# A change to a kernel

A Trainium2 kernel in Tile. Each change is traced through the code before it is run; then its result is given, and at the end why.

## The inputs

From the reference program:

~~~python
D_MODEL = 1024
BATCH = 1
SEQ = 512
DEPTH = 2
RW_HEADS = 8
RW_HEAD_DIM = 64
RW_WIDTH = RW_HEADS * RW_HEAD_DIM
RW_DECAY_RANK = 64
RW_ICLR_RANK = 64
RW_GATE_RANK = 128
RW_COLS = 3 * RW_WIDTH + RW_DECAY_RANK + RW_ICLR_RANK + RW_GATE_RANK
RW_GN_EPS = 64e-5
RET_HEADS = 4
RET_QK_DIM = 64
RET_V_DIM = 128
RET_QK_WIDTH = RET_HEADS * RET_QK_DIM
RET_V_WIDTH = RET_HEADS * RET_V_DIM
RET_COLS = 2 * RET_QK_WIDTH + 2 * RET_V_WIDTH
RET_CHUNK = 128
ROPE_BASE = 10000.0
SG_GROUPS = 4
SG_CHUNK = 128
SG_WIDTH = 512
SG_GROUP_DIM = SG_WIDTH // SG_GROUPS
SG_COLS = 2 * SG_WIDTH
N_BRANCH = 3
BRANCH_WIDTH = 512
GATE_COLS = N_BRANCH * D_MODEL
IN_COLS = RW_COLS + RET_COLS + SG_COLS + GATE_COLS
D_FF = 2816
CONV_WIDTH = 3
EPS = 1e-6
kernel_name = "hybrid_rwkv7_retention_sgu_gated_merge"
~~~

The reference program's inputs, by name, type and shape:

~~~text
x: float32 [1, 512, 1024]
norm1_g: float32 [2, 1024]
w_in: float32 [2, 1024, 7424]
rw_mu: float32 [2, 1792]
rw_w0: float32 [2, 512]
rw_w_up: float32 [2, 64, 512]
rw_a0: float32 [2, 512]
rw_a_up: float32 [2, 64, 512]
rw_g_up: float32 [2, 128, 512]
rw_k_k: float32 [2, 512]
rw_k_a: float32 [2, 512]
rw_r_k: float32 [2, 8, 64]
rw_lnx_g: float32 [2, 8, 64]
rw_lnx_b: float32 [2, 8, 64]
sg_ln_g: float32 [2, 512]
sg_ln_b: float32 [2, 512]
sg_w_s: float32 [2, 4, 128, 128]
sg_b: float32 [2, 4, 128]
w_branch: float32 [2, 3, 512, 1024]
w_out: float32 [2, 1024, 1024]
norm2_g: float32 [2, 1024]
ffn_w_up: float32 [2, 1024, 5632]
ffn_conv_w: float32 [2, 3, 5632]
ffn_conv_b: float32 [2, 5632]
ffn_w_down: float32 [2, 2816, 1024]
final_g: float32 [1024]
~~~

## The kernel

This version passes the check below. Parts that the changes do not touch are left out, as marked.

~~~python
import math
from contextlib import ExitStack, nullcontext, suppress
import numpy as np
import concourse.bass as bass
from concourse import mybir
F32 = mybir.dt.float32
F32R = mybir.dt.float32r
AF = mybir.ActivationFunctionType
ALU = mybir.AluOpType
AX = mybir.AxisListType
ADD, SUB, MUL, POW, MAX = ALU.add, ALU.subtract, ALU.mult, ALU.pow, ALU.max
L = 2
D = 1024
S = 512
NC = 4
NFF = 22
DFF = 2816
RWC, RETC, SGC = 1792, 1536, 1024
NU, NR, NFP = 31, 16, 39
FIRST = (12, 4, 0, 8)
FILL = (36, 2, 1)
KEPT = 6
SEQ = "0 H 0 S 0 U S U S 0 S 0 0 S 2 2 Y 0 0 2 1 2 1 2 1 2 1 2 1 2 1 1 1"
NRAW = 3
RING = 4096
AHEAD = {None: 2, "p": 4, "r": 3, "f": 3, "u": 5, "q": 4}
DEEP = 6
EXP_HALF = math.exp(-0.5)
PC = {}
# ... lines 30 to 34 left out
NPC = _o
CC = {}
# ... lines 37 to 40 left out
NCC = _o
class Emit:
    def __init__(self, ctx, tc, a, plan=None):
# ... lines 44 to 47 left out
        tp = lambda n, b, **k: ctx.enter_context(tc.tile_pool(name=n, bufs=b, **k))
        self.pp = tp("pp", 6)
        self.cp = tp("cp", 1)
        self.wp = tp("wp", 2)
# ... lines 52 to 55 left out
        self.ps = tp("ps", 4, space=bass.MemoryType.PSUM)
        self.dp = tp("dp", 1, space=bass.MemoryType.DRAM)
        self.cnt = 0
    def nm(self, s):
        self.cnt += 1
        return f"{s}_{self.cnt}"
    def u(self, shape=(128, 512), dt=F32, n="u"):
        return self.up.tile(list(shape), dt, name=self.nm(n), tag="u")
    def acc(self, shape=(128, 512)):
        return self.pa.tile(list(shape), F32, name=self.nm("acc"), tag="acc")
    def sm(self, shape=(128, 512)):
        return self.ps.tile(list(shape), F32, name=self.nm("sm"), tag="sm")
    def small(self, shape, n="s", bufs=None):
        kw = {} if bufs is None else {"bufs": bufs}
        return self.sp.tile(list(shape), F32, name=self.nm(n), tag=n, **kw)
    def rw(self, shape, n, bufs):
        return self.rwp.tile(list(shape), F32, name=self.nm(n), tag=n, bufs=bufs)
    def r(self, shape=(128, 512), dt=F32, n="r"):
        return self.rg.tile(list(shape), dt, name=self.nm(n), tag="r")
    def unit(self, name, l, i, c0, n=512):
        at = len(self.used)
        self.used.append((name, l, i, c0, n, self.pool))
        if self.plan is None:
            self.load(self.used[at])
            self.part(self.used[at])
            return self.parts.pop()
        assert self.plan[at] == self.used[at]
        done = 0
        while self.npart < len(self.plan):
            u = self.plan[self.npart]
            if u[5] == "p" and done > 1 and self.npart > at:
                break
            done += 1
            if self.npart > at and (self.npart - at > AHEAD[u[5]] or u[5] == "f" and self.fp is None):
                break
            while self.nraw < len(self.plan) and self.nraw < self.npart + (DEEP if self.plan[self.nraw][5] == "q" else NRAW):
                self.load(self.plan[self.nraw])
            self.part(u)
        return self.parts.pop(0)
    def kept(self, i):
        if self.keep:
            self.tc.keep_in_program_order(i)
    def load(self, u):
        name, l, i, c0, n, _ = u
        raw = self.u(n="wr") if u[5] == "q" and self.nraw % 2 else self.wp.tile([128, 512], F32, name=self.nm("wr"), tag="wr", bufs=NRAW)
        src = self.tsum[(l, *i)] if name == "tsum" else self.a[name][l, i]
        with self.tc.high_priority():
            self.kept(self.nc.sync.dma_start(raw[:, :n], src[:, c0:c0 + n]))
        self.raws.append(raw)
        self.nraw += 1
    def part(self, u):
        raw, n, pool = self.raws.pop(0), u[4], u[5]
        self.turn = (self.turn + 1) % 5 if pool in ("p", "q") else 4
        if pool is None or self.turn < 3:
            hi, lo = [self.wp.tile([128, 512], F32R, name=self.nm(t), tag=t, bufs=3) for t in ("wh", "wl")]
        else:
            hi, lo = [{"f": self.f, "r": self.r, "u": self.u, "p": self.u, "q": self.u}[pool](dt=F32R, n=t) for t in ("sh", "sl")]
        with self.tc.high_priority() if pool in (None, "p", "q") else nullcontext():
            self.kept(self.nc.scalar.copy(hi[:, :n], raw[:, :n]))
            self.kept(self.nc.vector.tensor_tensor(lo[:, :n], raw[:, :n], hi[:, :n], op=SUB))
        self.parts.append((hi, lo))
        self.npart += 1
    def split(self, src, al=None):
        al = al or self.u
        hi, lo = al(dt=F32R, n="hi"), al(dt=F32R, n="lo")
        self.nc.scalar.copy(hi, src)
        self.nc.vector.tensor_tensor(lo, src, hi, op=SUB)
        return hi, lo
    def mm3(self, ps, w, x, start, stop, **kw):
        (wh, wl), (xh, xl) = w, x
        def mm(*x, **y):
            i = self.nc.tensor.matmul(*x, **y, **kw)
            if self.pin:
                self.tc.keep_in_program_order(i)
        mm(ps, wh, xl, start=start, stop=False)
        mm(ps, wh, xh, start=False, stop=False)
        mm(ps, wl, xh, start=False, stop=stop)
    def matF(self, ps, w, xs):
        for _ in self.matFg(ps, w, xs):
            pass
    def matFg(self, ps, w, xs):
        K = len(xs)
        for k0 in range(0, K, 4):
            nk = min(4, K - k0)
            hi, lo = self.unit(*w[:3], w[3] + k0 * 128, nk * 128)
            for j in range(nk):
                k = k0 + j
                sl = slice(j * 128, j * 128 + 128)
                self.mm3(ps, (hi[:, sl], lo[:, sl]), xs[k], k == 0, k == K - 1)
            yield
    def colF(self, l, idx):
        ps = self.acc()
        self.matF(ps, ("wall", l, idx, 0), self.h)
        return ps
    def supK(self, l, idx):
        pss = [self.acc() for _ in range(NC)]
        for k in range(8):
            w = self.unit("wall", l, idx + k // 2, k % 2 * 512)
            xh, xl = self.h[k]
            for c in range(NC):
                cs = slice(c * 128, c * 128 + 128)
                self.mm3(pss[c], (xh[:, cs], xl[:, cs]), w, k == 0, k == 7)
            if k < 7:
                yield
        return pss
    def supT(self, l, idx):
        w = [self.unit("wall", l, idx + k // 2, k % 2 * 512) for k in range(8)]
        for c in range(NC):
            ps = self.acc()
            for k in range(8):
                (wh, wl), (xh, xl) = w[k], self.h[k]
                xh, xl = xh[:, c * 128:c * 128 + 128], xl[:, c * 128:c * 128 + 128]
                self.mm3(ps, (xh, xl), (wh, wl), k == 0, k == 7)
            yield c, ps
    def norm_z(self, st, xj, gname):
        g = self.p(gname, len(st["z"]))
        hi, lo = self.u(dt=F32R, n="hi"), self.u(dt=F32R, n="lo")
        self.kept(self.nc.scalar.activation(hi, xj, AF.Copy, scale=g))
        self.kept(self.nc.vector.scalar_tensor_tensor(lo, xj, g, hi, op0=MUL, op1=SUB))
        st["z"].append((hi, lo))
    def norm_sq(self, st, xj):
        sq = self.u(n="sq")
        self.kept(self.nc.scalar.activation(sq, xj, AF.Square))
        if st["acc"] is not None:
            self.kept(self.nc.vector.tensor_tensor(sq, st["acc"], sq, op=ADD))
        st["acc"] = sq
    def turned(self, o, T, t, q):
        self.nc.vector.transpose(T.rearrange("p (f j d) -> p j f d", j=4, d=32), t.rearrange("p (j f d) -> p j f d", j=4, d=32))
        d = self.trip(T, q)
        for f in range(4):
            q.dma_start(o[32 * f:32 * f + 32, :].rearrange("d (a x) -> d a x", a=4), d[:, f * 128:f * 128 + 128].rearrange("(a d) x -> d a x", d=32))
    def trip(self, t, q):
        d = self.dp.tile([128, 512], F32, name=self.nm("tr"))
        q.dma_start(d, t)
        return d
    def sums(self, l):
        P, V, po = self.nc.gpsimd, self.nc.vector, self.tc.keep_in_program_order
        for q in range(NFF // 2):
            b = [self.pp.tile([128, 512], F32, name=self.nm("pre"), tag="pre") for _ in range(4)]
            for i, t in enumerate(b):
                po(P.dma_start(t, self.a["wdt"][l - 1, 2 * q + i // 2][:, i % 2 * 512:i % 2 * 512 + 512]))
            yield
            for p, o, x, op in ((7, 3, 1, SUB), (5, 1, 0, SUB), (6, 0, 3, ADD), (4, 2, 0, SUB)):
                po(V.tensor_tensor(b[o], b[o], b[x], op=op))
                self.tsum[l, q, p] = self.dp.tile([128, 512], F32, name=self.nm("ts"))
                po(P.dma_start(self.tsum[l, q, p], b[o]))
                if p == 5:
                    yield
            yield
    def presum(self, l, ok=True):
        if ok and l == L - 1:
            next(self.sum, None)
    def norm_new(self):
        return {"z": [], "acc": None}
    def norm_stats(self, st):
        nc = self.nc
        pt = self.sm((128, 4))
        for c in range(NC):
            self.tc.keep_in_program_order(nc.tensor.matmul(pt[:, c:c + 1], st["acc"][:, c * 128:c * 128 + 128], self.c("ones")[:, 0:1], start=True, stop=True))
        ms = self.small((128, 4), "ms")
        nc.vector.tensor_scalar(ms, pt, 1.0 / D, 1e-6, op0=MUL, op1=ADD)
        self.rsT = self.small((128, 4), "rs")
        nc.gpsimd.tensor_tensor(self.rsT, ms, self.c("mhalf")[:, 0:4], op=POW)
    def norm_rows(self):
        pb = self.sm()
        for c in range(NC):
            self.tc.keep_in_program_order(self.nc.tensor.transpose(pb[:, c * 128:c * 128 + 128], self.rsT[:, c:c + 1].to_broadcast([128, 128]), self.c("ident")))
        self.rsF = self.small((128, 512), "rsF", bufs=1)
        self.nc.scalar.copy(self.rsF, pb)
    def norm_bcast(self, st, cols):
        nc, po = self.nc, self.tc.keep_in_program_order
# ... lines 227 to 231 left out
        nc.scalar.activation(rms, pb, AF.Sqrt, scale=1.0 / D, bias=self.c("eps"))
        self.rsF = self.small((128, 512), "rsF", bufs=1)
        for c in range(NC):
            cs = slice(c * 128, c * 128 + 128)
            nc.vector.reciprocal(self.rsF[:, cs], rms[:, cs])
        if cols:
            t = self.u((128, 4, 4, 32), n="rst")
            nc.vector.transpose(t.rearrange("p c b r -> p (c b r)"), self.rsF)
            self.rsT = self.small((128, 4), "rs")
            for b in range(4):
                nc.gpsimd.tensor_copy(self.rsT[32 * b:32 * b + 32, :], t[32 * b:32 * b + 32, :, b, 0])
    def firstK(self, st):
        self.h, self.pin = st["z"], True
        pss = [self.acc() for _ in FIRST]
        for k in range(8):
            if k == 6:
                self.norm_stats(st)
            elif k == 7:
                self.norm_rows()
            hi, lo = self.unit("wk0", 0, k, 0)
            for i, ps in enumerate(pss):
                s = slice(i * 128, i * 128 + 128)
                self.mm3(ps, (hi[:, s], lo[:, s]), self.h[k], k == 0, k == 7)
        self.pin = False
        return pss
    def firstF(self, l, ids, st, at):
        self.h = st["z"]
        pss = [self.acc() for _ in ids]
        gs = [self.matFg(ps, ("wall", l, i, 0), self.h) for ps, i in zip(pss, ids)]
        self.pin = True
        for i, g in enumerate(gs + gs):
            if i == at:
                self.norm_bcast(st, l and ids[0] == 12)
            next(g)
        self.pin = False
        return pss
    def c(self, n):
        i = list(CC).index(n)
        end = list(CC.values())[i + 1] if i + 1 < len(CC) else NCC
        return self.con[:, CC[n]:end]
    def p(self, n, j):
        return self.pc[:, PC[n] + j:PC[n] + j + 1]
    def run(self):
        nc, tc, a, V = self.nc, self.tc, self.a, self.nc.vector
        self.con = self.cp.tile([128, NCC], F32, name="con")
        self.tsum = {}
        self.rst = self.cp.tile([128, 512], F32, name="rst")
        self.bonesR = self.cp.tile([128, 128], F32R, name="bonesR")
        self.ones = self.cp.tile([128, 128], F32R, name="ones")
        V.memset(self.rst, 1.0)
        wu = self.acc()
        for i in range(5):
            nc.tensor.matmul(wu[:, 0:256], self.rst[:, 0:128], self.rst[:, 256:512], start=True, stop=True)
        self.pc = self.sp.tile([128, 64], F32, name="g1", tag="g1", bufs=1)
        st = self.norm_new()
        xs = [self.u(n="x") for _ in range(8)]
        self.keep = True
        with tc.high_priority():
            tc.keep_in_program_order(nc.scalar.dma_start(self.pc[:, 0:8], a["pcols"][0][:, PC["n1"]:PC["n1"] + 8]))
            for j in range(8):
                tc.keep_in_program_order((nc.scalar if j in (1, 3) else nc.sync).dma_start(xs[j], a["xT"][:, j, :]))
                if self.plan and j in (0, 1, 2):
                    self.load(self.plan[self.nraw])
        tc.keep_in_program_order(nc.scalar.copy(self.small((128, 1), "ms"), self.rst[:, 0:1]))
        tc.keep_in_program_order(nc.scalar.copy(self.ones, self.rst[:, 0:128]))
        for step in "z0 w z1 w z2 w z3 s0 s1 w z4 s2 z5 s3 w c z6 s4 w z7 s5 s6 s7 w w".split():
            if step == "w":
                if self.plan:
                    if self.nraw == self.npart:
                        self.load(self.plan[self.nraw])
                    self.part(self.plan[self.npart])
            elif step == "c":
                g1 = self.pc
                self.load_pc(0)
                tc.keep_in_program_order(nc.scalar.dma_start(self.con, a["con"]))
                self.pc, g1 = g1, self.pc
            elif step[0] == "z":
                self.norm_z(st, xs[int(step[1])], "n1")
            else:
                self.norm_sq(st, xs[int(step[1])])
        self.keep, self.pc = False, g1
        xd = [a["xT"][:, j, :] for j in range(8)]
        for l in range(L):
            mg = self.mixer(l, st)
            st = self.norm_new()
            x = self.wout(l, mg, xd, st)
            st["sq"] = self.split(st["acc"])
            act = self.ffn_up(l, st, x if l == L - 1 else None)
            if l == L - 1:
                self.last(act)
            else:
                st = self.norm_new()
                x, xd = self.ffn_down(l, act, x, st)
                st["sq"] = self.split(st["acc"])
            self.rp.__exit__(None, None, None)
            self.fp = None
    def load_pc(self, l):
        self.pc = self.sp.tile([128, NPC], F32, name=self.nm("pc"), tag="pc")
        self.tc.keep_in_program_order(self.nc.scalar.dma_start(self.pc, self.a["pcols"][l]))
    def mixer(self, l, nst):
        self.pool = None
        with self.tc.tile_pool(name=f"rw{l}", bufs=1) as rp:
            self.rwp = rp
            self.filler = self.fillers(l)
            st = self.rwkv(l, nst)
        for _ in self.filler:
            pass
        self.rp = self.tc.tile_pool(name=f"ff{l}", bufs=NFP)
        self.fp = self.rp.__enter__()
        self.gup, self.bs, self.ws = self.f(n="gup"), self.f((128, 4, 128), n="bs"), self.f((128, 4, 128), n="ws")
        with self.tc.high_priority():
            self.nc.sync.dma_start(self.gup, self.a["gup"][l])
        self.nc.sync.dma_start(self.bs.rearrange("p g i -> p (g i)"), self.a["sgb"][l:l + 1, :].to_broadcast([128, 512]))
        self.nc.sync.dma_start(self.ws, self.a["sgw"][l])
        self.pool = "f"
        sg, out = self.sgu_v(l), self.rwkv_out(l, *st)
        self.nc.vector.tensor_tensor(self.ws, self.ws, self.c("le").unsqueeze(1).to_broadcast([128, 4, 128]), op=MUL)
        self.qk = []
        for c in range(NC):
            self.qk.append(self.f(n="qkT"))
            self.turned(self.qk[c], self.f(n="qkt"), self.ro[c], self.nc.sync)
        self.wsp = self.split(self.ws.rearrange("p g i -> p (g i)"), self.f)
        for step in (sg, sg, out, sg, None, out, sg, out, out):
            next(step) if step else self.sgu_bias()
        yrw, ysg, mg, out, m2 = self.yrw, [], [], [], 0
        self.pool = "r"
        rest = self.sgu_u(l, range(2, 4))
        rows = iter([(None, 0, (0, 1)), (0, 1), (1, 2, (2,)), (2, 3, (3,)), (3, None)])
        for step in SEQ.split():
            if step == "S":
                ysg += self.ret_row(*next(rows))
            elif step == "H":
                self.ret_heads()
            elif step == "U":
                next(rest), next(rest)
            elif step == "Y":
                yret = self.ret_out()
            elif step == "0":
                mg.append(self.merge(l, 0, len(mg), yrw))
            elif step == "2":
                mg[m2] = self.merge(l, 2, m2, ysg, mg[m2])
                m2 += 1
            else:
                out.append(self.split(self.merge(l, 1, len(out), yret, mg[len(out)], self.nc.vector), self.f))
        return out
    def fillers(self, l):
        yield from self.gates(l)
        yield from self.ret_proj(l)
        self.ug = []
        yield from self.sgu_u(l, range(2))
    def gates(self, l):
        self.gd = {}
        for br in range(3):
            for m in range(8):
                pg = self.acc()
                g = self.matFg(pg, ("wall", l, 34 + br * 8 + m, 0), self.h)
                next(g)
                yield
                next(g)
                t = self.u(n="gth")
                self.nc.vector.tensor_tensor(t, pg, self.rsF, op=MUL)
                self.nc.scalar.activation(t, t, AF.Tanh, scale=0.5)
                d = self.dp.tile([128, 512], F32, name=self.nm("gd"))
                self.nc.scalar.dma_start(d, t)
                self.gd[br, m] = d
                yield
    def fill(self, n, pin=False):
        self.pin = pin
        for _ in range(n):
            next(self.filler, None)
        self.pin = False
    def f(self, shape=(128, 512), dt=F32, n="a"):
        return self.fp.tile(list(shape), dt, name=self.nm(n), tag="a")
    def rwkv(self, l, nst):
        nc, V, A, a = self.nc, self.nc.vector, self.nc.scalar, self.a
        T, P = nc.tensor, nc.gpsimd
        q8 = lambda t: t.rearrange("p (c t) -> p c t", t=64)
# ... lines 409 to 419 left out
        po(V.tensor_scalar(nkk, pcol("kk", 4), -0.5, None, op0=MUL))
        n2, pr, sw = self.small((128, 4, 8), "n2"), self.small((128, 4, 16), "pr"), self.small((128, 4, 8), "sw")
        Ws = []
        for i in range(2):
            wua, s = self.u(n="wua"), self.u(dt=F32R, n="wus")
            self.tc.keep_in_program_order(nc.scalar.dma_start(wua, a["wua"][l, i]))
            A.copy(s, wua)
            Ws.append((wua, s))
        ready = dict(zip(FIRST, self.firstF(l, FIRST[:3], nst, 3) if l else self.firstK(nst)))
        for i, (wua, s) in enumerate(Ws):
            self.tc.keep_in_program_order(P.tensor_tensor(s[64:128, :], wua[64:128, :], s[64:128, :], op=SUB))
            Ws[i] = s
        def col(m):
            ps = ready.pop(m) if m in ready else self.colF(l, m)
            p = self.r(n="rwp")
            V.tensor_tensor(p, ps, self.rsF, op=MUL)
            t = self.r(n="rwc")
            A.activation(t, p, AF.Identity, scale=omu[:, m:m + 1])
            V.scalar_tensor_tensor(t[:, 1:], p[:, :511], self.p("mu", m), t[:, 1:], op0=MUL, op1=ADD)
            return t
        wa = col(12)
        Xs = []
        for i in range(2):
            x = self.u(n="wax")
            for h in range(2):
# ... lines 445 to 447 left out
                else:
                    P.tensor_copy(o, s)
            hi, lo = self.u(dt=F32R, n="hi"), self.u(dt=F32R, n="lo")
            A.copy(hi, x)
            P.tensor_tensor(lo, x, hi, op=SUB)
            Xs.append((hi, lo))
        GB = self.rwp.tile([128, 32, 128], F32, name=self.nm("GB"))
        F = self.rwp.tile([128, 4, 8], F32, name=self.nm("F"))
        xb, U, St = [self.rwp.tile([128, 4, 64], F32, name=self.nm(n)) for n in ("XB", "U", "S")]
# ... lines 457 to 459 left out
        def cols3(m):
            kc.append(col(4 + m))
            rc.append(col(m))
            Vf.append(col(8 + m))
        def prep(m):
            k, r, v = kc[m], rc[m], Vf[m]
            ms = slice(m * 128, m * 128 + 128)
            pL, pA = self.sm(), self.sm()
            for o, w, (xh, xl) in zip((pL, pA), Ws, Xs):
                T.matmul(o, w[:, ms], xl, start=True, stop=False)
                T.matmul(o, w[:, ms], xh, start=False, stop=True)
            x, y = [self.rw((128, 8, 128), n, 4) for n in ("X", "Y")]
            bk = self.rw((128, 8, 2, 64), "bk", 4)
            t1, t2, t3 = [self.rw((128, 2, 512), "cs", 3) for _ in range(3)]
            ld = t1[:, 0, :]
            cx = t1.rearrange("p a t -> p (a t)")[:, 504:1024].rearrange("p (c t) -> p c t", t=65)
# ... lines 476 to 517 left out
        def bonus(m):
            kp, r, v = kc[m], rc[m], Vf[m]
            V.scalar_tensor_tensor(kp, r, self.p("rk", m), kp, op0=MUL, op1=MUL)
            kh, kl = self.split(kp, self.r)
            pbn = self.sm()
            po(T.matmul(pbn, self.bonesR, kl, start=True, stop=False))
            po(T.matmul(pbn, self.bonesR, kh, start=False, stop=True))
            V.tensor_tensor(kp, v, pbn, op=MUL)
            bv.append(kp)
# ... lines 527 to 546 left out
        V.tensor_scalar(gd, gd, 0.5, 0.5, op0=MUL, op1=ADD)
        def turn(o, d, head):
            n = o.shape[1] // 2
            for h in range(2):
                for j in range(2):
                    r = 64 * head(h) + 32 * j
                    nc.sync.dma_start(o[r:r + 32, :].rearrange("d (e x) -> d e x", e=2), d[hv[h], j * n:j * n + n].rearrange("(e d) x -> d e x", d=32))
        def vturn(m):
            t, o = self.r(n="vT"), self.r(n="Vt")
            V.transpose(t.rearrange("p (j c d) -> p c j d", j=2, d=32), Vf[m].rearrange("p (c j d) -> p c j d", j=2, d=32))
            turn(o, self.trip(t, nc.sync), lambda h: 1 - h)
            Vf[m] = o
        def bturn(m, g):
            t, o = self.r(n="bkT"), self.r(n="bkS")
            V.transpose(t.rearrange("p (q c d) -> p c q d", c=4, d=32), BK[m][:, 4 * g:4 * g + 4].rearrange("p c a (e d) -> p c (a e) d", d=32))
            d = self.trip(t, nc.sync)
            for a in range(2):
                turn(o[:, 256 * a:256 * a + 256], d[:, 256 * a:256 * a + 256], lambda h: h ^ a)
            back.append((BK[m][:, 4 * g:4 * g + 4].rearrange("p c a (e d) -> p a c e d", d=32), o.rearrange("p (a e c d) -> p a c e d", a=2, e=2, d=32)))
# ... lines 566 to 573 left out
        n2 = n2.rearrange("p m c -> p (m c)")
# ... lines 575 to 577 left out
        def turns():
            for m in range(4):
                bturn(m, 0)
        self.solve(GB, n2, turns)
        yT, mh = [], [(m, h) for m in range(4) for h in range(2)]
        def mm(o, l, r, start=False):
            po(T.matmul(o, l, r, start=start, stop=True, skip_group_check=True))
# ... lines 585 to 588 left out
        Q = self.sm((128, 2, 4, 64))
        for m, h in mh:
            mm(Q[hv[h], 1, m, :], Y[m][hv[1 - h], 0, 0:64], vop(hv[1 - h], m, 0), m == 0)
        for c in range(8):
# ... lines 593 to 607 left out
            Q = self.sm((128, 2, 4, 64)) if c < 7 else None
# ... lines 609 to 656 left out
        nc, V, A, T, a = self.nc, self.nc.vector, self.nc.scalar, self.nc.tensor, self.a
# ... lines 658 to 671 left out
    def solve(self, G, n2, then):
        V, A, T = self.nc.vector, self.nc.scalar, self.nc.tensor
# ... lines 674 to 676 left out
        def diag(d):
            for i, R in enumerate(grp):
                g = G[R, :, 32 * (i % 2):32 * (i % 2) + 32]
                o, s = (d[R], g) if d is GD else (g, d[R])
                if i < 2:
                    A.copy(o, s)
                else:
                    self.nc.gpsimd.tensor_copy(o, s)
        GD = self.rw((128, 32, 32), "cs", 3)
# ... lines 686 to 688 left out
        NS = self.rw((128, 32, 32), "cs", 3)
        TS = self.rw((128, 32, 32), "cs", 3)
        TMP = self.rwp.tile([128, 288], F32, name=self.nm("TMP"))
# ... lines 692 to 696 left out
        V.tensor_tensor(NS, NS, nu.unsqueeze(1).to_broadcast([128, 32, 32]), op=MUL)
# ... lines 698 to 703 left out
        V.tensor_tensor(TS, TS, nu.unsqueeze(2).to_broadcast([128, 32, 32]), op=MUL)
        TD = self.rw((128, 32, 32), "cs", 3)
        for e in (slice(0, 16), slice(16, 32)):
            V.transpose(TD[:, :, e].rearrange("p u s -> p s u"), TS[:, :, e].rearrange("p t s -> p s t"))
        TT = self.rw((128, 32, 32), "cs", 3)
# ... lines 709 to 733 left out
    def ret_proj(self, l):
        nc, V, A, a = self.nc, self.nc.vector, self.nc.scalar, self.a
# ... lines 736 to 745 left out
        self.ro, self.vt, self.yg, self.R, self.Rc, self.sc = [], [], [], None, None, None
        qs = [self.u(n="qs") for _ in pss]
        for c, ps in enumerate(pss):
            A.activation(qs[c], ps, AF.Identity, scale=self.rsT[:, c:c + 1])
        yield
        rot, pss = self.rotate(l, qs, tabs), []
        del qs
        for i, out in ((18, self.vt), (22, self.yg)):
            g = self.supK(l, i)
            while True:
                try:
                    next(g)
                except StopIteration as e:
                    pss = e.value
                    break
                next(rot, None)
                yield
            for c, ps in enumerate(pss):
                t = self.u(n="vt")
                A.activation(t, ps, AF.Identity, scale=self.rsT[:, c:c + 1])
# ... lines 766 to 769 left out
                out.append(t)
            yield
    def tabs(self, l, c):
        t = [self.u((128, 2, 256), n="tab") for _ in range(2)]
        for i in range(2):
            self.nc.gpsimd.dma_start(t[i], self.a["rot"][:, i, c:c + 2, :])
        return t
    def rotate(self, l, qs, tabs):
        nc, V, a, po = self.nc, self.nc.vector, self.a, self.tc.keep_in_program_order
        for c in range(NC):
            s = qs.pop(0)
            tab = tabs[c // 2]
            src = s.rearrange("p (h e d) -> p h e d", e=2, d=32)
            Cc, Ss = [t[:, c % 2, :].rearrange("p (h d) -> p h d", d=32) for t in tab]
            o = self.u(n="ro")
            ov = o.rearrange("p (h e d) -> p h e d", e=2, d=32)
            b = self.u((128, 8, 2, 32), n="rb_")
            po(V.tensor_tensor(ov, src, Cc.unsqueeze(2).to_broadcast([128, 8, 2, 32]), op=MUL))
            po(V.tensor_tensor(b[:, :, 0, :], src[:, :, 1, :], Ss, op=MUL))
            yield
            po(V.tensor_tensor(b[:, :, 1, :], src[:, :, 0, :], Ss, op=MUL))
            po(V.tensor_tensor(ov[:, :, 0, :], ov[:, :, 0, :], b[:, :, 0, :], op=SUB))
            po(V.tensor_tensor(ov[:, :, 1, :], ov[:, :, 1, :], b[:, :, 1, :], op=ADD))
            self.ro.append(o)
            yield
    def ret_heads(self):
        A, V = self.nc.scalar, self.nc.vector
        self.qF, self.kF = [], []
        for c in range(NC):
            t = self.r((128, 4, 4, 32), n="qF")
            A.copy(t, self.qk[c].rearrange("p (a j d) -> p j a d", j=4, d=32))
            t = t.rearrange("p j a d -> p j (a d)")
            self.qF.append(t[:, 0:2])
            self.kF.append(t[:, 2:4])
        del self.qk
        self.kd = []
        for c in range(NC - 1):
            kd = self.r((128, 4, 64), n="kd")
            V.tensor_tensor(kd, self.ro[c][:, 256:512].rearrange("p (h d) -> p h d", d=64),
                            self.c("kdec").unsqueeze(2).to_broadcast([128, 4, 64]), op=MUL)
            self.kd.append(kd)
    def ret_row(self, read, score, gates=()):
        nc, V, A, T, po = self.nc, self.nc.vector, self.nc.scalar, self.nc.tensor, self.tc.keep_in_program_order
        hv = [slice(0, 64), slice(64, 128)]
        out = [self.sgu_out(g) for g in gates]
        R, X, hd = self.R, [self.sm((128, 4, 128)) for _ in range(2)], [(j, h) for j in range(2) for h in range(2)]
        new = [True, True]
        def mm(h, i, lhsT, rhs, stop=True):
            po(T.matmul(X[h][:, i, :], lhsT, rhs, start=new[h], stop=stop, skip_group_check=True))
            new[h] = False
        if read is not None:
            v, g = self.vt[read], self.yg[read]
            for j, h in hd:
                i = 2 * j + h
                mm(h, j, self.sc[:, j, h, :], v[:, 128 * i:128 * i + 128], read == 0)
            for j, h in hd if read else ():
                mm(h, j, self.qF[read][hv[h], j, :], self.Rc[hv[h], j, :])
        if score is not None:
            for j, h in hd:
                mm(h, 2 + j, self.kF[score][hv[h], j, :], self.qF[score][hv[h], j, :])
        if read is not None:
            y = self.u((128, 2, 2, 128), n="ry")
            for h in range(2):
                A.copy(y[:, :, h, :], X[h][:, 0:2, :])
        if score is not None:
            sc = self.u((128, 2, 2, 128), n="sc")
            rm = self.c("rmask").rearrange("p (j h i) -> p j h i", h=2, i=128)
            for h in range(2):
                V.tensor_tensor(sc[:, :, h, :], X[h][:, 2:4, :], rm[:, :, h, :], op=MUL)
            self.sc, self.Rc = sc, R
            if score < NC - 1:
                kd, v = self.kd.pop(0), self.vt[score]
                pk = self.sm((128, 2, 128))
# ... lines 843 to 847 left out
                    if score == 0:
                        V.tensor_copy(Rn[:, j, :], pk[:, j, :])
                    else:
                        V.scalar_tensor_tensor(Rn[:, j, :], R[:, j, :], self.c("rdec")[:, j:j + 1], pk[:, j, :], op0=MUL, op1=ADD)
                self.R = Rn
        if read is not None:
            y = y.rearrange("p j h e -> p (j h) e")
            sq = self.u((128, 4, 128), n="rsq")
            A.activation(sq, y, AF.Square)
            ss = self.small((128, 4), "rss")
            V.tensor_reduce(ss, sq, axis=AX.X, op=ADD)
            V.tensor_scalar(ss, ss, 4.0 / 128, 4e-6, op0=MUL, op1=ADD)
            rr = self.small((128, 4), "rrr")
            nc.gpsimd.tensor_tensor(rr, ss, self.c("mhalf")[:, 0:4], op=POW)
            for i in range(4):
                o = g[:, 128 * i:128 * i + 128]
                V.scalar_tensor_tensor(o, y[:, i, :], rr[:, i:i + 1], o, op0=MUL, op1=MUL)
        return out
    def ret_out(self):
        out = []
        for h in range(4):
            pt = self.sm()
            for c in range(NC):
                self.tc.keep_in_program_order(self.nc.tensor.transpose(pt[:, c * 128:c * 128 + 128], self.yg[c][:, h * 128:h * 128 + 128], self.c("ident")))
            out.append(self.split(pt, self.f))
        return out
    def sgu_v(self, l):
        nc, V, A, a = self.nc, self.nc.vector, self.nc.scalar, self.a
        self.vg = []
        for c, ps in self.supT(l, 30):
            v = self.r(n="sgv")
            A.activation(v, ps, AF.Gelu, scale=self.rsT[:, c:c + 1])
            st = self.small((128, 6), "bst")
            V.bn_stats(st, v)
            mv = self.small((128, 2), "bmv")
            V.bn_aggr(mv, st)
            ve = self.small((128, 1), "bve")
            V.tensor_scalar(ve, mv[:, 1:2], 1e-6, None, op0=ADD)
            rs = self.small((128, 1), "brs")
            nc.gpsimd.tensor_tensor(rs, ve, self.c("mhalf")[:, 0:1], op=POW)
            V.tensor_scalar(v, v, mv[:, 0:1], rs[:, 0:1], op0=SUB, op1=MUL)
            self.vg.append(v)
            yield
    def sgu_u(self, l, gs):
        for g in gs:
            pu = self.acc()
            f = self.matFg(pu, ("wall", l, 26 + g, 0), self.h)
            next(f)
            yield
            next(f)
            ug = self.u(n="sgu")
            self.nc.vector.tensor_tensor(ug, pu, self.rsF, op=MUL)
            self.nc.scalar.activation(ug, ug, AF.Gelu)
            self.ug.append(ug)
            yield
    def sgu_bias(self):
        nc, V = self.nc, self.nc.vector
        bs = self.bs
        pb = self.sm((128, 4, 128))
        for i in (1, 0):
            nc.tensor.matmul(pb, self.ones, self.wsp[i], start=i == 1, stop=i == 0)
        for g in range(4):
            V.scalar_tensor_tensor(bs[:, g, :], pb[:, g, :], self.p("sb", g), bs[:, g, :], op0=MUL, op1=ADD)
    def sgu_out(self, g):
        V, T = self.nc.vector, self.nc.tensor
        pm = self.sm((128, 4, 128))
        for c in range(NC):
            self.tc.keep_in_program_order(T.matmul(pm[:, c, :], self.vg[c][:, g * 128:g * 128 + 128], self.ws[:, g, :], start=True, stop=True))
        t = self.u((128, 4, 128), n="sgm")
        V.scalar_tensor_tensor(t, pm, self.p("sg", g), self.bs[:, g, :].unsqueeze(1).to_broadcast([128, 4, 128]), op0=MUL, op1=ADD)
        t2 = t.rearrange("p c i -> p (c i)")
        V.tensor_tensor(t2, t2, self.ug[g], op=MUL)
        return self.split(t2, self.f)
    def merge(self, l, br, m, y, sum=None, add=None):
        nc = self.nc
        t = self.f(n="gth")
        nc.gpsimd.dma_start(t, self.gd[br, m])
        ps = self.acc()
        self.matF(ps, ("wall", l, 58 + br * 4 + m // 2, m % 2 * 512), y)
        nc.vector.scalar_tensor_tensor(t, t, 1.0, ps, op0=ADD, op1=MUL)
        if sum is None:
            return t
        (add or nc.gpsimd).tensor_tensor(sum, sum, t, op=ADD)
        return sum
    def wout(self, l, mg, xd, st):
        nc, V = self.nc, self.nc.vector
        out = []
        for m in range(8):
            xi = self.u(n="xi")
            nc.sync.dma_start(xi, xd[m])
            ps = self.acc()
            self.matF(ps, ("wall", l, 70 + m, 0), mg)
            V.scalar_tensor_tensor(xi, ps, 0.5, xi, op0=MUL, op1=ADD)
            out.append(xi)
            self.norm_z(st, xi, "n2")
            self.norm_sq(st, xi)
        return out
    def ffn_up(self, l, st, x):
        nc, V, A = self.nc, self.nc.vector, self.nc.scalar
        nt = [0]
        self.xt = []
        def at(**kw):
            nt[0] += 1
            return (self.f if nt[0] <= NFP else self.r)(dt=F32R, n="ah")
        act, pair = [], []
        first = self.firstF(l, (78, 79, 80), st, 3)
        self.sum = self.sums(l)
        self.presum(l)
        for i in range(NFF):
            if x and i % 2 == 1 and i < 17:
                o = self.r(n="xt")
                self.turned(o, self.r(n="xT"), x[i // 2], nc.gpsimd)
                self.xt.append(o.rearrange("p (a c d) -> p c a d", c=4, d=32))
            cs = []
            self.keep = l == L - 1 and i > 1
            for j in (i, NFF + i):
                ps = first.pop(0) if first else self.colF(l, 78 + 2 * i + (j >= NFF))
                if pair:
                    act.append(self.halves(*pair, i // 2 - 1, at))
                    pair = []
                u = self.u(n="fu")
                V.tensor_tensor(u, ps, self.rsF, op=MUL)
                t = self.u(n="cv")
                A.activation(t, u, AF.Identity, scale=self.p("cw2", j), bias=self.p("cb", j))
                V.scalar_tensor_tensor(t[:, 1:], u[:, :511], self.p("cw1", j), t[:, 1:], op0=MUL, op1=ADD)
                V.scalar_tensor_tensor(t[:, 2:], u[:, :510], self.p("cw0", j), t[:, 2:], op0=MUL, op1=ADD)
                cs.append(t)
                self.presum(l, i < NFF - 2 and (i % 2 or j > i))
            g, v = cs
            th = self.u(n="fth")
            A.activation(th, g, AF.Silu)
            V.scalar_tensor_tensor(th, th, 2.0, v, op0=MUL, op1=MUL)
            if l < L - 1:
                act.append(self.split(th, at))
            elif i % 2 == 0:
                even = th
            else:
                pair = [even, th]
        self.keep = False
        if pair:
            act.append(self.halves(*pair, NFF // 2 - 1, at))
        return act
    def halves(self, a, b, q, at):
        V, P, h = self.nc.vector, self.nc.gpsimd, [slice(0, 256), slice(256, 512)]
        s, d = [self.wp.tile([128, 512], F32, name=self.nm(t), tag=t, bufs=3) for t in ("wh", "wl")]
        ab = self.dp.tile([128, 512], F32, name=self.nm("ab"))
        if q % 2 == 0:
            self.s4 = self.dp.tile([128, 512], F32, name=self.nm("s4"))
        P.dma_start(ab[:, h[0]], a[:, h[0]])
        P.dma_start(ab[:, h[1]], b[:, h[0]])
        V.tensor_tensor(s[:, h[0]], a[:, h[1]], b[:, h[1]], op=ADD)
        V.tensor_tensor(s[:, h[1]], s[:, h[0]], a[:, h[0]], op=SUB)
        V.tensor_tensor(d[:, h[0]], b[:, h[0]], s[:, h[1]], op=SUB)
        P.dma_start(self.s4[:, h[q % 2]], d[:, h[0]])
        V.tensor_tensor(d[:, h[1]], a[:, h[0]], a[:, h[1]], op=SUB)
        t = hi, lo = at(), at()
        for o, x in ((h[0], d[:, h[1]]), (h[1], b[:, h[1]])):
            self.nc.scalar.copy(hi[:, o], x)
            V.tensor_tensor(lo[:, o], x, hi[:, o], op=SUB)
        return self.split(s, at), t, ab, self.s4
    def ffn_down(self, l, act, x, st):
        nc, V = self.nc, self.nc.vector
        self.load_pc(l + 1)
        xd = []
        for m in range(8):
            ps = self.acc()
            self.matF(ps, ("wdn", l, m, 0), act)
            V.scalar_tensor_tensor(x[m], ps, 0.5, x[m], op0=MUL, op1=ADD)
            self.norm_z(st, x[m], "n1")
            self.norm_sq(st, x[m])
            d = self.dp.tile([128, 512], F32, name=self.nm("xd"))
            nc.gpsimd.dma_start(d, x[m])
            xd.append(d)
        return x, xd
    def last(self, act):
        nc, V, A, P, po = self.nc, self.nc.vector, self.nc.scalar, self.nc.gpsimd, self.tc.keep_in_program_order
        Q, H = NFF // 2, [slice(0, 512), slice(512, 1024)]
        fg = [self.u(n="fg") for _ in range(2)]
        ss, bias = self.small((128, NC), "fss", 1), self.small((128, NC), "fbi", 1)
        self.pin = True
        def unit(p, q):
            if p > 3:
                return self.unit("tsum", L - 1, (q, p), 0)
            return self.unit("wdt", 0, 2 * q + (p > 1), 512 * (p == 3))
        def prod(ps, x, at, r, w, first, end, **kw):
            cs = slice(at + 128 * r, at + 128 * r + 128)
            self.mm3(ps, (x[0][:, cs], x[1][:, cs]), w, first, end, **kw)
        def fetch(src, n):
            o = self.u(n="sp")
            po(nc.sync.dma_start(o[:, :n], src[:, :n]))
            return o, n
        def both(o, n):
            hi, lo = self.f(dt=F32R, n="hi"), self.f(dt=F32R, n="lo")
            po(A.copy(hi[:, :n], o[:, :n]))
            po(V.tensor_tensor(lo[:, :n], o[:, :n], hi[:, :n], op=SUB))
            return hi, lo
        def side(i):
            if i % 4 == 1 and i // 4 < Q:
                raws.append(fetch(act[i // 4][2], 512))
            if i % 8 == 3 and i // 8 < 5:
                raws.append(fetch(act[i // 4 + 1][3], 512))
            if i == 42:
                raws.append(fetch(act[Q - 1][3], 256))
            if i >= 8 and i % 4 == 0:
                ab.append(both(*raws.pop(0)))
            if i >= 10 and i % 8 == 2 and len(s4) < 5:
                s4.append(both(*raws.pop(0)))
        def half(ps):
            t = self.u(n="e")
            po(A.activation(t, ps, AF.Copy, scale=0.5))
            return t
        def addx(ps, h, c):
            y = self.r(n="v")
            for j in range(4):
                v = lambda t: t[:, 128 * j:128 * j + 128].rearrange("p (a d) -> p a d", d=32)
                x = self.xt[4 * h + j][:, c]
                V.scalar_tensor_tensor(v(y), v(ps), 0.5, x, op0=MUL, op1=ADD)
            return y
        def plus(y, ps, z):
            return V.scalar_tensor_tensor(y, ps, 0.5, z, op0=MUL, op1=ADD)
        def square(y, s):
            return A.activation(self.u(n="sq")[:, 0:y.shape[1]], y, AF.Square, accum_out=s)
        def factor(s, b):
            rs = self.small((128, 1), "frs", 4)
            po(A.activation(rs, s, AF.Sqrt, scale=1.0 / D, bias=b))
            po(V.reciprocal(rs, rs))
            return rs
        pss = {p: [(self.acc if p in (7, 5) else self.sm)() for _ in range(2)] for p in (7, 5, 6, 4)}
        self.pool, ab, s4, e1, f0, raws, n = "q", [], [], [], [], [], 0
        for q in range(Q):
            self.keep = q > 1
            s, t = act[q][:2]
            for p in (7, 5, 6, 4) if q < Q - 1 else (6, 7, 5, 4):
                w = unit(p, q)
                side(n)
                n += 1
                x, at = {7: (t, 0), 5: (s, 0), 6: (s, 256), 4: (t, 256)}[p]
                for r in range(2):
                    prod(pss[p][r], x, at, r, w, q == 0, q == Q - 1)
                if q == Q - 1 and p in (6, 7):
                    for r in range(2):
                        (e1 if p == 6 else f0).append(half(pss[p][r]))
            if 0 < q < 3:
                self.presum(L - 1)
            if q == 1:
                for h in range(2):
                    nc.gpsimd.dma_start(fg[h], self.a["fgr"][:, H[h]].to_broadcast([128, 512]))
        out = {1: pss[6], 2: [self.acc() for _ in range(2)], 3: [self.acc() for _ in range(2)]}
        def go(p, q, r, w):
            x, at = {1: lambda: (ab[q], 0), 2: lambda: (ab[q], 256), 3: lambda: (s4[q // 2], q % 2 * 256)}[p]()
            prod(out[p][r], x, at, r, w, q == 0 and p > 1, q == Q - 1, skip_group_check=p == 1)
        v = {}
        for q in range(Q):
            w = unit(1, q)
            if q == 0:
                ab.append(both(*raws.pop(0)))
# ... lines 1104 to 1109 left out
            if q < 2:
                v[2, q], v[3, q] = addx(pss[5][q], 1, 2 + q), addx(pss[5][q], 1, q)
            elif q < 4:
                v[1, q - 2] = addx(pss[4][q - 2], 0, q)
            elif q < 6:
                y, r = e1[q - 4], q - 4
# ... lines 1116 to 1190 left out
_INV_FREQ = [float.fromhex(s) for s in (
# ... lines 1192 to 1218 left out
    cs = np.stack([np.cos(ang.astype(np.float64)), np.sin(ang.astype(np.float64))], 0)
# ... lines 1220 to 1224 left out
def _chunks(w):
    K, N = w.shape
    return w.reshape(K // 128, 128, N // 128, 128).transpose(2, 1, 0, 3).reshape(N // 128, 128, K)
def _tblock(w):
    return w.reshape(4, 2, 128, 512).transpose(0, 2, 1, 3).reshape(4, 128, 1024)
def _cols(v):
    return v.reshape(-1, 128).T
def _layout(i):
    wall, pcols = [], []
# ... lines 1234 to 1252 left out
        pcols.append(np.concatenate([_cols(c[n]) for n in PC], 1))
# ... lines 1254 to 1266 left out
def kernel(**inputs):
# ... lines 1268 to 1272 left out
    for last in (False, True):
        nc = _bacc.Bacc("TRN2", target_bir_lowering=False, num_devices=1, dynamic_dma_scratch_size=RING)
        args = {n: nc.dram_tensor(n, v.shape, F32, kind="ExternalInput").ap() for n, v in arrays.items()}
        args["out"] = nc.dram_tensor("out", (NC, 128, D), F32, kind="ExternalOutput").ap()
# ... lines 1277 to 1286 left out
~~~

## The check

Each version is built for the chip and then run in the instruction-level simulator with its race detector on. The run must end, and the outputs must be finite and agree with the reference within bounds. A version can fail by a data race, a semaphore race, a deadlock, NaN or inf, wrong values, a read of memory that it has not written, or a refusal by the build. The simulator fills memory that was never written with NaN and refuses most reads of bytes that still belong to an earlier tile. Tile gives a tile its slot at its first write; tiles of one tag take their slots in the order in which the code first writes them, while other ready work may be reordered; a deadlock over slots is found when the kernel is built.

## Change 1, to the kernel above

~~~diff
--- before.py
+++ after.py
@@ -159,14 +159,19 @@
                 yield
         return pss
     def supT(self, l, idx):
-        w = [self.unit("wall", l, idx + k // 2, k % 2 * 512) for k in range(8)]
-        for c in range(NC):
-            ps = self.acc()
+        w = []
+        for cs in ((0, 1), (2, 3)):
+            pss = [self.acc() for _ in cs]
             for k in range(8):
-                (wh, wl), (xh, xl) = w[k], self.h[k]
-                xh, xl = xh[:, c * 128:c * 128 + 128], xl[:, c * 128:c * 128 + 128]
-                self.mm3(ps, (xh, xl), (wh, wl), k == 0, k == 7)
-            yield c, ps
+                if len(w) == k:
+                    w.append(self.unit("wall", l, idx + k // 2, k % 2 * 512))
+                xh, xl = self.h[k]
+                for ps, c in zip(pss, cs):
+                    self.mm3(ps, (xh[:, c * 128:c * 128 + 128], xl[:, c * 128:c * 128 + 128]), w[k], k == 0, k == 7)
+                if cs[0] and k in (2, 5):
+                    yield None, None
+            for c in cs:
+                yield c, pss[c % 2]
     def norm_z(self, st, xj, gname):
         g = self.p(gname, len(st["z"]))
         hi, lo = self.u(dt=F32R, n="hi"), self.u(dt=F32R, n="lo")
@@ -316,7 +321,7 @@
             st = self.norm_new()
             x = self.wout(l, mg, xd, st)
             st["sq"] = self.split(st["acc"])
-            act = self.ffn_up(l, st, x if l == L - 1 else None)
+            act = self.ffn_up(l, st, x)
             if l == L - 1:
                 self.last(act)
             else:
@@ -349,9 +354,9 @@
         self.qk = []
         for c in range(NC):
             self.qk.append(self.f(n="qkT"))
-            self.turned(self.qk[c], self.f(n="qkt"), self.ro[c], self.nc.sync)
+            self.turned(self.qk[c], self.f(n="qkt"), self.ro[c], self.nc.gpsimd)
         self.wsp = self.split(self.ws.rearrange("p g i -> p (g i)"), self.f)
-        for step in (sg, sg, out, sg, None, out, sg, out, out):
+        for step in (sg, sg, out, sg, out, sg, None, out, sg, out, sg):
             next(step) if step else self.sgu_bias()
         yrw, ysg, mg, out, m2 = self.yrw, [], [], [], 0
         self.pool = "r"
@@ -875,6 +880,9 @@
         nc, V, A, a = self.nc, self.nc.vector, self.nc.scalar, self.a
         self.vg = []
         for c, ps in self.supT(l, 30):
+            if ps is None:
+                yield
+                continue
             v = self.r(n="sgv")
             A.activation(v, ps, AF.Gelu, scale=self.rsT[:, c:c + 1])
             st = self.small((128, 6), "bst")
@@ -948,13 +956,15 @@
         self.xt = []
         def at(**kw):
             nt[0] += 1
-            return (self.f if nt[0] <= NFP else self.r)(dt=F32R, n="ah")
+            own = (self.u if 12 < nt[0] <= 28 else self.f) if l == L - 1 else self.f
+            return (own if nt[0] < 4 * (NFF // 2) else self.r)(dt=F32R, n="ah")
         act, pair = [], []
         first = self.firstF(l, (78, 79, 80), st, 3)
         self.sum = self.sums(l)
         self.presum(l)
+        zn = []
         for i in range(NFF):
-            if x and i % 2 == 1 and i < 17:
+            if l == L - 1 and i % 2 == 1 and i < 17:
                 o = self.r(n="xt")
                 self.turned(o, self.r(n="xT"), x[i // 2], nc.gpsimd)
                 self.xt.append(o.rearrange("p (a c d) -> p c a d", c=4, d=32))
@@ -965,8 +975,15 @@
                 if pair:
                     act.append(self.halves(*pair, i // 2 - 1, at))
                     pair = []
-                u = self.u(n="fu")
-                V.tensor_tensor(u, ps, self.rsF, op=MUL)
+                if l < L - 1 or 2 * i + (j > i) < 10:
+                    u = self.u(n="fu")
+                    V.tensor_tensor(u, ps, self.rsF, op=MUL)
+                    if l == L - 1 and not first:
+                        zn.append(self.renorm(x[len(zn)], len(zn)))
+                        if len(zn) == 8:
+                            self.h = zn
+                else:
+                    u = ps
                 t = self.u(n="cv")
                 A.activation(t, u, AF.Identity, scale=self.p("cw2", j), bias=self.p("cb", j))
                 V.scalar_tensor_tensor(t[:, 1:], u[:, :511], self.p("cw1", j), t[:, 1:], op0=MUL, op1=ADD)
@@ -987,6 +1004,10 @@
         if pair:
             act.append(self.halves(*pair, NFF // 2 - 1, at))
         return act
+    def renorm(self, x, k):
+        t = self.r(n="zt")
+        self.nc.vector.scalar_tensor_tensor(t, x, self.p("n2", k), self.rsF, op0=MUL, op1=MUL)
+        return self.split(t, self.f)
     def halves(self, a, b, q, at):
         V, P, h = self.nc.vector, self.nc.gpsimd, [slice(0, 256), slice(256, 512)]
         s, d = [self.wp.tile([128, 512], F32, name=self.nm(t), tag=t, bufs=3) for t in ("wh", "wl")]
~~~

### Trace

1. The hunks in order.
- `supT`: two passes of two token blocks. Two `acc` PSUM tiles are open at a time, the weight units are appended on the first pass, and there are two extra `yield None, None`.
- `run`: `ffn_up` gets `x` on both layers.
- `mixer`: `turned` for `qkT` goes on the gpsimd queue (tag "a" tiles, DRAM tiles). The step tuple gets two more `sg`.
- `sgu_v`: passes the None yields on.
- `ffn_up.at`: new choice among tags "a" (`self.f`), "u" and "r" for the split activations.
- `ffn_up`: the `xt` condition becomes `l == L - 1`. On layer 1 columns 2 to 9 build `zn`, and from column 10 `u = ps`.
- `renorm`: new; one "r" tile and two "a" tiles per call.

2. Does the generator count match? `supT` pass (0,1) has `cs[0]` = 0, so it gives no None and yields c=0, c=1. Pass (2,3) yields None after k=2 and k=5, then c=2, c=3. That is six yields. The tuple `(sg, sg, out, sg, out, sg, None, out, sg, out, sg)` holds six `sg` and four `out`, so four `vg` tiles exist and no StopIteration arises.

3. Are the PSUM groups sound? On pass (2,3) `pss[c % 2]` gives index 0 for c=2 and 1 for c=3, matching `zip(pss, cs)`. Each group starts at k=0 and stops at k=7 in its own `acc` tile, so one group's first matmul does not clear another's bits; the Trainium skill's PSUM page makes that clearing per bank and quadrant. Two `acc` tiles stay open across the second and third `out` steps. The bodies of `rwkv_out` and the `pa` bufs are left out, so nothing is claimed about how many `out` needs.

4. Do the units keep order? At the first `next(sg)`, `len(w) == k` holds for k=0..7, so all eight units are drawn there, as before. On pass (2,3) `len(w)` is 8 and none is drawn. With pool "f", `part` sets `turn` to 4 and takes hi and lo from `self.f`: 16 tiles. The latest of their last reads are the k=7 matmuls of pass (2,3), emitted at the fifth `sg`. Before that, tag "a" holds at most gup, bs, ws (3), qkT (4), wsp (2), units (16) and, if each `out` splits once into "a", 6: a total of 31, plus up to 4 passing `qkt`. That is 35 against `NFP` = 39. Whatever the hidden part adds is not known.

5. Is `turned` on gpsimd legal? It is a plain fp32 copy SBUF to DRAM and back, neither a transposing DMA nor a PSUM access. The second DMA reads what the first wrote, and the Trainium skill's DMA page says the queue does not order these; the dependency on tile `d` supplies the wait. The same helper is called on gpsimd for `xt` with the same shapes. This closes.

6. `at` on layer 0, by hand. `own` is `self.f` since `l == L - 1` is false. The return is `own if nt[0] < 4 * (NFF // 2) else self.r`, and 4 * 11 = 44. For each i, `act.append(self.split(th, at))` calls `at` twice, so `nt` runs 1 to 44. Trip i=0 takes "a" tiles 1, 2; i=10 takes 21, 22; i=19 takes 39, 40; i=21 takes 43 from "a" and 44 from "r". Tag "a" is asked for 43 tiles. The removed test was `nt[0] <= NFP`, which stopped at 39.

7. How many slots has tag "a"? `self.rp = self.tc.tile_pool(name=f"ff{l}", bufs=NFP)` with `NR, NFP = ..., 16, 39` gives 39, and `f` passes no `bufs` override. The diff does not change `NFP`. So activation tile 40, the lo half of act[19], needs a slot that some earlier activation gives back, even if every tile from the mixer is already gone.

8. Can an earlier activation be released? All are read in `ffn_down`: for m in 0..7, `self.matF(ps, ("wdn", l, m, 0), act)` reads every one of the 22 pairs. The release of act[0] needs its last read, in m=7. Could the m=7 group start before act[19] exists? Its `acc` tile is first written after those of m=0..6. PSUM has eight banks in all and `ps` has 4 bufs, so `pa` can hold at most 4 banks; a fifth `acc` needs one of the first four, m=0 to 3, returned. Each is returned only after its evacuation `V.scalar_tensor_tensor(xi...)`-style read of `ps`, here `V.scalar_tensor_tensor(x[m], ps, 0.5, x[m], ...)`, which needs the stop matmul at k=21. That accumulation includes k=19, which needs tile 40.

9. The circle is therefore: tile 40 waits for act[0] or another of the first 39; that waits for the m=7 matmuls; those wait for an `acc` slot; that waits for one of m=0 to 3 to finish; each of those needs tile 40. Reordering of ready work does not open it, since no member is ready. Layer 0 always runs this path. The slot deadlock is found while building.

10. Layer 1 of `at`, briefly. `12 < nt <= 28` takes 16 tiles from "u", leaving 12 + 15 = 27 activations in "a". `zn` adds 16. After the q=9 `halves` the count is 24 + 16 = 40 against 39. Does this also lock? `zn` is last read by the i=21 columns, which do not depend on the q=9 activations by data, so those reads could go ahead. It is a tight place, unproved, and reached after the layer 0 fault.

11. Is `zn` complete and in time? `first` has three entries, so `not first` first holds at column 2. Columns 2 to 9 give k=0..7, and `self.h = zn` is set after column 9's matmuls were issued with the old `h`. Column 10 takes `u = ps`. `renorm` computes x * n2 * rsF, so the scale applied per token before the matmul equals the former scale after it. The values agree.

12. Are the new PSUM reads legal? `A.activation(t, u, ...)` reads PSUM on ScalarE, and `V.scalar_tensor_tensor(t[:, 1:], u[:, :511], ..., t[:, 1:])` has one PSUM tensor input and one in SBUF. The Trainium skill's PSUM page allows one PSUM tensor input per VectorE instruction. Reads of one bank by two engines are ordered through `t`, which ScalarE writes before VectorE reads it.

13. Weighing. The `supT`, `turned`, `renorm` and direct-PSUM edits close on the printed lines, apart from the hidden `rwkv_out`. The layer 0 count of 43 live tiles in 39 slots holds on every schedule and is met at build, ahead of any numeric comparison. The forecast is a slot deadlock.

Verdict before the run: it deadlocks (chance of passing: 4 in 100).

### Result

The version deadlocked.

~~~text
DeadlockException: Deadlock detected!
Tile ah_1526_7283 (needed by I-7285, InstTensorTensor from kernel.py::122) is waiting for a slot of tag 'a' of pool 'ff0' (bufs=39); all of that tag's slots are held by ah_1133_5552, ah_1134_5553, ah_1147_5608, ah_1148_5609, ah_1168_5701, ah_1169_5702, ah_1189_5794, ah_1190_5795, ah_1210_5887, ah_1211_5888, ah_1231_5980, ah_1232_5981, ah_1252_6073, ah_1253_6074, ah_1273_6166, ah_1274_6167, ah_1294_6259, ah_1295_6260, ah_1315_6352, ah_1316_6353, ah_1336_6445, ah_1337_6446, ah_1357_6538, ah_1358_6539, ah_1378_6631, ah_1379_6632, ah_1399_6724, ah_1400_6725, ah_1420_6817, ah_1421_6818, ah_1441_691 [cut]
Tile wr_1574_7493 (needed by I-7494, InstDMACopy from kernel.py::103) is waiting for a slot of tag 'wr' of pool 'wp' (bufs=3); all of that tag's slots are held by wr_1558_7423, wr_1561_7441, wr_1571_7475.
If the tiles on a line above must be live at the same time, raise bufs= for their tag or give some of them another tag.
  line 1298, in kernel: with suppress(_Noted), _tile.TileContext(nc, schedule_with_timeline_sim=True) as tc, ExitStack() as ctx:
~~~

## Trying a fix

Steps 6 to 9 found it: `ah_1526_7283`, written by an `InstTensorTensor`, is the lo half of act[19], request 40 for tag 'a' of 'ff0' with 39 slots. The holder list is cut. The limit `nt[0] <= NFP` must return; it bounds both layers.

~~~diff
--- before.py
+++ after.py
@@ -958,5 +958,5 @@
             nt[0] += 1
             own = (self.u if 12 < nt[0] <= 28 else self.f) if l == L - 1 else self.f
-            return (own if nt[0] < 4 * (NFF // 2) else self.r)(dt=F32R, n="ah")
+            return (own if nt[0] <= NFP else self.r)(dt=F32R, n="ah")
         act, pair = [], []
         first = self.firstF(l, (78, 79, 80), st, 3)
~~~

Layer 0 again asks 39 activation tiles of tag "a" and five of tag "r", as in the passing version. On layer 1 tag "a" holds 12 + 11 = 23 activations beside the 16 of `zn`, exactly 39, which also removes the 40 of step 10. Tag "r" keeps eight `xt` and five activations, as before. The risk is tag "u", whose size is left out and which holds 16 activations into `last`; the values look sound. Chance of passing: 79 in 100.

The patched version passed the check.

The run confirms that layer 0 no longer outruns tag "a"; the patched version was not run on a chip. The patch cures the fault and gives up only the raised limit, on both layers. "request 40 for tag 'a'" is loose to the point of error: it is the fortieth activation tile, after the mixer's tiles. Nor is it true that the limit "must return": a limit for layer 0 alone would also remove this fault. Layer 1's margin was not tested alone.

## Why change 1 failed

The deciding rule, from the code and the message, is that tiles live together must not outnumber their tag's slots. All 22 pairs of layer 0 are live together, because `ffn_down` reads the whole of `act` for every `m`. Before the change, `nt[0] <= NFP` tied the number of activation tiles in tag "a" to the pool's own `bufs` and sent the other five to "r".

On a chip. The build stops while the instructions are being ordered, so no program exists and nothing reaches a chip.

The trace in hindsight. Steps 6 to 9 decided it, and they hold. Step 8 bounds the hidden `pa` bufs by eight banks less four for `ps`, so it needed no left-out line. Step 4 assumed that each hidden `out` splits once, and step 3 left its `acc` needs open; the patched version keeps both edits, and it passed.

Step 10's doubt about layer 1 was not reached in the failing version, so whether 27 activations plus 16 `zn` tiles would lock was not run. The patched version has no such excess: 12 + 11 = 23 activations plus 16 make exactly 39.

To carry over. When a change alters the threshold that sends tiles to one tag or another, count for every layer the tiles of that tag that must be live at the same time, those of its other users included, and compare that number with its `bufs`.
